# A change to a kernel

A Trainium2 kernel in raw Bass. Each change is traced through the code before it is run; then its result is given, and at the end why.

## The inputs

From the reference program:

~~~python
D_MODEL = 1024
BATCH = 1
SEQ = 512
DEPTH = 2
GRID_W = 64
CTX_LEN = 256
N_MIXERS = 2
N_MLA_LAYERS = (DEPTH + 1) // 2
N_GDN_LAYERS = DEPTH // 2
DEEPNORM_ALPHA = (2.0 * DEPTH) ** 0.25
DEEPNORM_BETA = (8.0 * DEPTH) ** -0.25
N_MOD = 6
LN_EPS = 1e-5
RMS_EPS = 1e-6
MLA_HEADS = D_MODEL // 128
MLA_Q_RANK = D_MODEL // 2
MLA_KV_RANK = D_MODEL // 4
MLA_NOPE = 128
MLA_ROPE = 64
MLA_V = 128
MLA_IN_W = MLA_Q_RANK + MLA_KV_RANK + MLA_ROPE
MLA_SCALE = (MLA_NOPE + MLA_ROPE) ** -0.5
Q_BLOCK = 128
ROPE_THETA = 10000.0
GDN_K_HEADS = D_MODEL // 128
GDN_V_HEADS = 2 * GDN_K_HEADS
GDN_DK = 128
GDN_DV = 128
GDN_KW = GDN_K_HEADS * GDN_DK
GDN_VW = GDN_V_HEADS * GDN_DV
GDN_QKV_W = 2 * GDN_KW + GDN_VW
GDN_IN_W = GDN_QKV_W + GDN_VW + 4 * GDN_V_HEADS
GDN_CONV = 5
CHUNK = 64
D_FF = int(math.ceil(8 * D_MODEL / 3 / 256)) * 256
N_MIXERS_2 = 3
EXPAND = 2
E_WIDTH = EXPAND * D_MODEL
HEAD_DIM = 128
N_Q_HEADS = E_WIDTH // HEAD_DIM
N_KV_HEADS = max(1, N_Q_HEADS // 4)
def setup_inputs(seed=0):
    out = dict(first_inputs(seed))
    for name, value in second_inputs(seed + 1).items():
        if name != "x":
            out[name + "_2"] = value
    return out
def setup_inputs(seed=0):
    import zlib
    import numpy as np
    out = dict(_drawn_inputs(seed))
    spreads = {}
    factors = {'ctx': 3.332,
     'b_mod': 6.288,
     'ln1_b': 4.061,
     'ln2_b': 3.774,
     'mla_q_norm': 8.0,
     'mla_kv_norm': 8.0,
     'gdn_norm': 8.0,
     'ctx_2': 8.0,
     'c_ctx_2': 5.061,
     'ada_b_2': 8.0,
     'attn_w_in_2': 2.947,
     'attn_sink_2': 8.0,
     's5_w_in_2': 4.284,
     's5_lam_re_2': 64.0,
     's5_lam_im_2': 64.0,
     's5_log_step_2': 64.0,
     's5_b_re_2': 64.0,
     's5_b_im_2': 64.0,
     's5_c_re_2': 64.0,
     's5_c_im_2': 64.0,
     's5_d_2': 4.739,
     's5_glu_w_2': 8.0,
     's5_glu_b_2': 64.0}
    for name, (base, spread) in spreads.items():
        noise = np.random.default_rng([zlib.crc32(name.encode()), seed]).standard_normal(out[name].shape)
        drawn = base * np.exp(spread * noise) if base else spread * noise
        out[name] = jnp.asarray(drawn.astype(out[name].dtype))
    for name, factor in factors.items():
        out[name] = (out[name] * factor).astype(out[name].dtype)
    return out
~~~

## The kernel

This version passes the check below. Parts that the changes do not touch are left out, as marked.

~~~python
import numpy as np
import concourse.bass as bass
from concourse import mybir
F32 = mybir.dt.float32
ACT = mybir.ActivationFunctionType
ALU = mybir.AluOpType
AX = mybir.AxisListType
D = 1024
LAT, CTX = 512, 256
T = LAT + CTX
KD = D // 128
GRID_W = 64
# ... lines 13 to 46 left out
        self.hu = f("hu", 2, KD, T)
        self.h, self.u = self.hu[:, 0], self.hu[:, 1]
        self.ring = f("ring", 2, SLOT)
# ... lines 50 to 71 left out
    def sem(self, name):
        self.sems += 1
        got = self.nc.alloc_semaphore(f"{name}_{self.sems}")
        self.live.append(got)
        return got
# ... lines 77 to 93 left out
        order = [p[0] for p in PRODUCTS]
# ... lines 95 to 97 left out
        at = self.first[order[i]]
# ... lines 99 to 102 left out
        return next((kt, per) for n, kt, per in PRODUCTS if n == name)
def stream(c, sp, name, ahead=True, more=None, flat=False):
    at, groups = c.first[name], c.ins["w_" + name].shape[0]
# ... lines 106 to 118 left out
def dense(c, name, x, segs, act, vec=None, act_frees=True, pool=None, vector=None, mods=None, late=None, pe_first=None, settle=None, head=None, start=None):
    nc = c.nc
    kt, per = c.shape_of(name)
    at, groups = c.first[name], c.ins["w_" + name].shape[0]
# ... lines 123 to 203 left out
def dense_tokens(c, name, x, width, out, turn):
    nc = c.nc
    kt, _ = c.shape_of(name)
    at, groups = c.first[name], c.ins["w_" + name].shape[0]
# ... lines 208 to 212 left out
    per = blocks // groups
# ... lines 214 to 274 left out
def dense_seven(c, name, x, n, act, sums, parts, vec=None, act_frees=True, pool=None, mods=None, late=None, head=None,
                ready=None, start=None, settle=None, three=None, over=False, after=None):
    nc = c.nc
    kt, _ = c.shape_of(name)
    q = kt // 2
    at, groups = c.first[name], c.ins["w_" + name].shape[0]
    plain = 1 if head else 0
    sem = lambda what: c.sem(f"{name}_{what}")
# ... lines 283 to 288 left out
    mixed, whole = sem("mixed"), sem("whole")
# ... lines 290 to 295 left out
    col = lambda a, k: a[:, k // 2, 128 * (k % 2):128 * (k % 2) + 128]
    bank = lambda s, j, h: c.P[:, 2 * s + j, 512 * h:512 * h + n]
    landed = lambda g, s: (g - s) * 8 + 16 * ((at + s) // 2 + 1)
    with nc.Block() as block:
# ... lines 300 to 314 left out
        def _(pe):
            mm = nc.tensor.matmul
# ... lines 317 to 477 left out
def dense_big(c, name, x, n, act, sums, parts, three, vec=None, pool=None, mods=None, ready=None, start=None):
    nc = c.nc
    kt, _ = c.shape_of(name)
    q = kt // 2
    cols = 128 * q
    at, w = c.first[name], c.ins["w_" + name]
    groups = w.shape[0] // 2
    zero, odd = at % 2, (at + 1) % 2
    sem = lambda what: c.sem(f"{name}_{what}")
# ... lines 487 to 491 left out
    a11_in, a21_in, mixed, whole = (sem(f) for f in ("a11_in", "a21_in", "mixed", "whole"))
# ... lines 493 to 500 left out
    with nc.Block() as block:
# ... lines 502 to 526 left out
        def _(pe):
            mm = nc.tensor.matmul
# ... lines 529 to 654 left out
class Head:
# ... lines 656 to 658 left out
        self.to = c.h if to is None else to
# ... lines 660 to 665 left out
        h, V = self.c.h, self.c.nc.vector
# ... lines 667 to 672 left out
    def scalar(self, act):
# ... lines 674 to 676 left out
        for k in range(KD):
            act.wait_ge(self.unit, k + 1)
            for e, (a, b) in enumerate(self.parts):
# ... lines 680 to 695 left out
def layer_norm(c, name, width, segs, gain, shift, base=None, conds=(), ctx=None, got=None, head=None, done=None):
# ... lines 697 to 703 left out
    with nc.Block() as block:
# ... lines 705 to 716 left out
        if conds:
            @block.gpsimd
            def _(pool):
                e = len(conds)
                col = lambda x: x.unsqueeze(2).broadcast_to([128, KD, e])
                mods = lambda at: c.mod[:, at:at + KD, conds[0]:conds[0] + e]
                nc.gpsimd.tensor_tensor(c.fold[:, 0, :, 0:e], mods(base + 8), col(c.vec[:, VEC_AT[gain]:VEC_AT[gain] + KD]), ALU.mult)
                nc.gpsimd.tensor_tensor(c.fold[:, 1, :, 0:e], mods(base + 8), col(c.vec[:, VEC_AT[shift]:VEC_AT[shift] + KD]), ALU.mult
# ... lines 725 to 738 left out
        def _(act):
# ... lines 740 to 748 left out
            if conds and head is None:
                act.wait_ge(s["folded"], 2)
                for k in range(KD):
                    act.wait_ge(s["unit"], k + 1)
                    for e, (a, b) in enumerate(segs):
# ... lines 754 to 777 left out
def attention(c, name, rounds, per, window, q, k, v, out, at, scale, rope=None, sink=None):
    nc = c.nc
    ahead, slots = 4, 5
# ... lines 781 to 787 left out
    for i in range(rounds):
        for j in range(per):
            for t in range(T // 128):
                if t >= LAT // 128:
                    tiles = [4, 5]
                elif window:
# ... lines 794 to 798 left out
    S = [c.P[:, 0, :], c.P[:, 1, :]]
# ... lines 800 to 803 left out
    sem = {n: c.sem(f"{name}_{n}") for n in
           ("const", "sinks", "score", "top", "negpeak", "prob", "sinkexp", "total", "inv",
            "unit", "turned", "probT", "o", "ocopied")}
    with nc.Block() as block:
# ... lines 808 to 825 left out
        def _(pe):
# ... lines 827 to 830 left out
            def score(n):
# ... lines 832 to 837 left out
                for a, b, key in segs:
# ... lines 839 to 842 left out
                    if key < LAT:
                        for x in edges:
                            to, of = a + 128 * (x - tiles[0]), 128 * (x - t + 1)
                            last = nc.tensor.matmul(S[n % 2][:, to:to + 128], c.ident[:, :], mask[:, of:of + 128], start=False,
# ... lines 847 to 855 left out
            def value(n):
# ... lines 857 to 860 left out
                for b, key in enumerate(tiles):
# ... lines 862 to 864 left out
            for n in range(U + ahead):
                if n < U:
                    score(n)
                if 0 <= n - ahead + 1 < U:
                    flip(n - ahead + 1)
                if n >= ahead:
                    value(n - ahead)
        @block.scalar
        def _(act):
# ... lines 874 to 889 left out
            for n in range(U + ahead - 1):
                if n >= ahead - 1:
                    copy(n - ahead + 1)
# ... lines 893 to 895 left out
        def _(dve):
# ... lines 897 to 926 left out
            for n in range(U + ahead):
# ... lines 928 to 931 left out
                if n >= ahead:
                    keep(n - ahead)
GDN_STEPS = 6
GDN_CHUNK = [[4, 5, 0, 1, 2, 3], [5, 4, 3, 2, 1, 0]]
def gdn_scratch(c):
    dram = lambda name, *shape: c.nc.dram_tensor(name, shape, F32, kind="Internal").ap()
    c.gdn = {"nt": dram("gdn_nt", 16, 128, 1536), "at": dram("gdn_at", 8, 4, 128, 512), "kt": dram("gdn_kt", 8, 128, 768),
# ... lines 939 to 955 left out
def gdn_prepare(c, qkv, cols, at):
    nc = c.nc
    kt, _ = c.shape_of("gdn_ba")
    first = c.first["gdn_ba"]
    flat = lambda x: x.rearrange("p a b -> p (a b)")
    N = 6 * 32
# ... lines 962 to 975 left out
    S = lambda name: c.sem("gdnprep_" + name)
    landed, mask_in, squared, summed, logged, rooted, scaled, copied, mid, sd, sa, sp_ = (
        S(n) for n in ("landed", "mask_in", "squared", "summed", "logged", "rooted", "scaled", "copied", "mid", "dve", "act", "pe"))
# ... lines 979 to 981 left out
    with nc.Block() as block:
# ... lines 983 to 1005 left out
        def _(act):
# ... lines 1007 to 1009 left out
            nc.scalar.activation(flat(two), flat(two), ACT.Exp).then_inc(sa, 1)
            act.wait_ge(sd, 3)
            nc.scalar.activation(flat(two), flat(two), ACT.Ln).then_inc(sa, 1)
            for h in range(2):
# ... lines 1014 to 1021 left out
                if h == 0:
                    act.wait_ge(sd, 5)
                    nc.scalar.activation(flat(w[2]), flat(w[2]), ACT.Exp)
                    nc.scalar.activation(flat(w[3]), flat(w[3]), ACT.Exp)
                    nc.scalar.activation(flat(w[4]), flat(w[4]), ACT.Exp).then_inc(sa, 1)
        @block.vector
        def _(dve):
# ... lines 1029 to 1055 left out
            for d in range(2):
                V.tensor_tensor(tdh(w[6])[:, :, d, :], a_in[:, :, d, :],
                                rows[:, 1, 16 * d:16 * d + 16].unsqueeze(1).broadcast_to([128, 6, 16]), ALU.add)
                last = V.tensor_scalar(tdh(w[7])[:, :, d, :], b_in[:, :, d, :], 1.0, None, ALU.mult)
            step(last)
            nc.vector.scalar_tensor_tensor(out=flat(w[0]), in0=flat(w[6]), scalar=-1.0, in1=flat(w[6]), op0=ALU.mult, op1=ALU.min)
            step(V.scalar_tensor_tensor(out=flat(w[1]), in0=flat(w[7]), scalar=-1.0, in1=flat(w[7]), op0=ALU.mult, op1=ALU.min))
            dve.wait_ge(sa, 1)
            step(V.tensor_scalar(flat(two), flat(two), 1.0, None, ALU.add))
            dve.wait_ge(sa, 2)
            V.scalar_tensor_tensor(out=flat(w[7]), in0=flat(w[7]), scalar=0.0, in1=flat(w[1]), op0=ALU.min, op1=ALU.subtract)
            step2 = V.scalar_tensor_tensor(out=flat(w[6]), in0=flat(w[6]), scalar=0.0, in1=flat(w[0]), op0=ALU.max, op1=ALU.add)
            step2.then_inc(mid, 1)
            dve.wait_ge(mid, 1)
            step(V.scalar_tensor_tensor(out=w[6], in0=w[6], scalar=-1.0, in1=rows[:, 0, :].unsqueeze(1).broadcast_to([128, 6, 32]),
# ... lines 1071 to 1081 left out
            V.tensor_tensor(flat(w[3]), flat(w[4]), flat(w[2]), ALU.subtract).then_inc(mid, 1)
            dve.wait_ge(mid, 3)
            step(V.tensor_tensor(flat(w[3]), flat(w[3]), flat(w[7]), ALU.add))
# ... lines 1085 to 1091 left out
            V.tensor_scalar(flat(w[5]), flat(w[2]), -1.0, None, ALU.mult).then_inc(mid, 1)
# ... lines 1093 to 1096 left out
def gdn_heads(c, qkv, cols, at, gain):
    nc = c.nc
    flat = lambda x: x.rearrange("p a b -> p (a b)")
    u, stat, ring = (flat(x) for x in (c.u[:, :, :], c.stat[:, :, :], c.ring[:, :, :]))
    tmp = c.tmp[:, :, :, :].rearrange("p a b c -> p (a b c)")
    cut = lambda x, a, n: x[:, a:a + n]
# ... lines 1103 to 1105 left out
    S, R, VW, VN = (cut(u, 3072 + 512 * n, 512).rearrange("p (d v n) -> p d v n", d=2, v=2) for n in range(4))
# ... lines 1107 to 1110 left out
    H = flat(c.h[:, :, :])
    mats = lambda x, w: x.rearrange("p (u n) -> p u n", n=w)
    near, far = ([mats(cut(H, 2304 * n + o, 768), 128) for n in range(2)] for o in (0, 768))
    x_lead, x_tail = ([mats(cut(H, 2304 * n + o, 192), 32) for n in range(2)] for o in (1536, 1728))
    X5 = [mats(cut(H, 2304 * n + 1920, 384), 64) for n in range(2)]
    V5 = mats(cut(ring, 4352, 768), 128)
    V6 = cut(tmp, 2048, 768).rearrange("p (d u n) -> p d u n", d=2, u=6)
    NB = [cut(ring, 1024 * n, 1024)[0:96].rearrange("p (r c) -> p r c", r=32) for n in range(2)]
    XTR = cut(ring, 2048, 1024)[0:96].rearrange("p (r c) -> p r c", r=32)
    prod = cut(ring, 3072, 256)[0:96]
    dvn = lambda x: x.rearrange("p (d v n) -> p d v n", d=2, v=2)
    GT = [dvn(x) for x in (cut(ring, 3328, 512), cut(ring, 3840, 512), cut(tmp, 1536, 512))]
    AT = [c.view(at + 512 * n, 2, 2, 128) for n in range(2)] + [dvn(cut(H, 4608 + 512 * n, 512)) for n in range(2)]
    KT = [c.view(at + 1024 + 768 * n, 6, 128) for n in range(2)]
    ms, rs = c.view(at + 3328, 8), c.view(at + 3336, 8)
    junk = c.view(at + 3344, 128)
    masks = qkv[:, 4:7, LAT:T].rearrange("p m (d n) -> p m d n", d=2)
    tri, strict, minus = masks[:, 0], masks[:, 1], masks[:, 2]
    six = lambda x: x.rearrange("p s v n -> p (s v) n")
    PF = c.P[:, :, :].rearrange("p a b -> p (a b)")
    bank = lambda n, w=512, o=0: PF[:, 512 * n + o:512 * n + o + w]
    PV = PF[:, 0:1536].rearrange("p (v x) -> p v x", v=2)
    PG = PF[:, 0:1536].rearrange("p (t k n) -> p t k n", t=6, k=2)
    PK = PF[:, 1536:1536 + T]
    PD = lambda n: bank(5 + n % 3).rearrange("p (d x) -> p d x", d=2)
    PA, PB, PC = ([bank(2 * k + d) for d in range(2)] for k in range(3))
    places = lambda hh: (bank(6), bank(7)) if hh else (bank(0), bank(1))
    lo, hi = slice(0, 64), slice(64, 128)
    of32 = lambda b: slice(32 * b, 32 * b + 32)
    pair = lambda x: x.rearrange("p (v n) -> p v n", v=2)
    sem = lambda name: c.sem("gdn_" + name)
    vt, vt_k, kt, kt_k, gram, gram_k, gta, gtd, dd, dex, ntd = (
# ... lines 1143 to 1149 stand in the diff
    f5, f5_k, fx, fx_k, f6, f6_k, fy, fy_k = (sem(n) for n in ("v5", "v5_kept", "x5", "x5_kept", "v6", "v6_kept", "x6", "x6_kept"))
    ks, r, vn, vw, vc, sn, st, qs, oq, av, oav = (
        sem(n) for n in ("ks", "r", "vn", "vw", "vc", "sn", "st", "qs", "oq", "av", "oav"))
    msq, mean, root, inv, unit, turn_o, kept_o, made = (
        sem(n) for n in ("msq", "mean", "root", "inv", "unit", "turn_o", "kept_o", "made"))
    per6 = lambda i, s, d: 2 * (6 * i + s) + d + 1
    per5 = lambda i, s, d: 2 * (5 * i + s) + d + 1
    per4 = lambda i, s, d: 2 * (4 * i + s) + d + 1
    chunk = GDN_CHUNK
    col = lambda i, q, s, d, v: cols[:, i, q, chunk[d][s], d, v:v + 1]
    vcols = lambda i, q, s, d: cols[:, i, q, chunk[d][s], d, :]
    value = lambda i, v, t: qkv[:, 16 + 2 * i + v, 128 * t:128 * t + 128]
    order = [(i, s) for i in range(HEADS) for s in range(GDN_STEPS)]
    with nc.Block() as block:
        @block.sync
        def _(sp):
            def fin_load(hh):
# ... lines 1167 to 1171 left out
                nt = c.gdn["nt"][hh].rearrange("p (d u n) -> p d u n", d=2, u=6)
                src = lambda k, d, b: c.gdn[k][i, h, d, :, b, :].rearrange("u (r n) -> r u n", r=32)
                n, done = hh % 2, fin_in[hh % 2]
                for e in range(2):
                    ev, od = of32(2 * e), of32(2 * e + 1)
                    sp.dma_start(near[n][ev, :, od], nt[ev, 0, :, od]).then_inc(done, 16)
                    sp.dma_start(near[n][od, :, ev], nt[od, 1, :, ev]).then_inc(done, 16)
                    sp.dma_start(x_lead[n][ev], src("xa", 0, 2 * e)).then_inc(done, 16)
                    sp.dma_start(x_lead[n][od], src("xb", 1, 2 * e + 1)).then_inc(done, 16)
                    sp.dma_start(x_tail[n][od], src("xb", 0, 2 * e + 1)).then_inc(done, 16)
                    sp.dma_start(x_tail[n][ev], src("xa", 1, 2 * e)).then_inc(done, 16)
                for e in range(2):
                    sp.dma_start(X5[n][of32(e), :, 32 * e:32 * e + 32], src("xa", 0, e)).then_inc(done, 16)
                    sp.dma_start(X5[n][of32(2 + e), :, 32 * e:32 * e + 32], src("xb", 1, 2 + e)).then_inc(done, 16)
                sp.dma_start(far[n][lo, :, hi], nt[lo, 0, :, hi]).then_inc(done, 16)
                sp.dma_start(far[n][hi, :, lo], nt[hi, 1, :, lo]).then_inc(done, 16)
            def diag_load(hh):
                i, h = hh // 2, hh % 2
                sp.wait_ge(xw[i], 32)
                if hh >= 2:
                    sp.wait_ge(vn, per6(*order[3 * (hh - 1) - 1], 1))
                for b in range(4):
                    of = slice(32 * b, 32 * b + 32)
                    for d, k in ((0, "xb"), (1, "xa")):
                        sp.dma_start(six(XT[hh % 2][of, d])[:, :, 32 * b:32 * b + 32],
                                     c.gdn[k][i, h, d, :, b, :].rearrange("u (r n) -> r u n", r=32)).then_inc(xt_in[hh % 2], 16)
            def keep_half(hh):
                i, h = hh // 2, hh % 2
                sp.dma_start(c.gdn["nt"][hh], NT[hh % 2].rearrange("p d s v n -> p (d s v n)")).then_inc(ntw[hh], 16)
                for b in range(4):
                    of = slice(32 * b, 32 * b + 32)
# ... lines 1203 to 1208 stand in the diff
                    sp.dma_start(c.gdn["kt"][i], flat(KT[i % 2])).then_inc(kt_out[i % 2], 16)
                sp.wait_ge(ntd, n + 1)
# ... lines 1211 to 1247 stand in the diff
                    load_kt(i + 2)
            sp.wait_ge(f6, 16)
            sp.dma_start(c.h[:, :, 0:LAT], c.spill[:, :, 0:LAT]).then_inc(h_back, 16)
            sp.wait_ge(kept_o, HEADS)
            c.prefetch(sp, "gdn_ba")
            sp.wait_ge(h_back, 16)
        @block.gpsimd
        def _(pool):
# ... lines 1256 to 1262 left out
            def load(i):
# ... lines 1264 to 1267 left out
                pool.dma_start(NB[i % 2].rearrange("p r c -> p (r c)"), c.gdn["nb"][i].rearrange("h d u b n -> (h d u b) n")
# ... lines 1269 to 1275 left out
            for i in range(HEADS):
                x = NB[i % 2]
                pool.wait_ge(nb_in[i], 16)
                for j in range(1, 31):
                    n = 31 - j
                    y = prod[:, 0:n * j].rearrange("p (r c) -> p r c", r=n)
                    step(P_.tensor_tensor(y, x[:, j + 1:32, j:j + 1].broadcast_to([96, n, j]),
                                          x[:, j:j + 1, 0:j].broadcast_to([96, n, j]), ALU.mult))
# ... lines 1284 to 1290 left out
                for k, of in (("xa", x), ("xb", XTR)):
                    pool.dma_start(c.gdn[k][i].rearrange("h d u b n -> (h d u b) n"), of.rearrange("p r c -> p (r c)")).then_inc(xw[i], 16)
            pool.wait_ge(xw[HEADS - 1], 32)
        @block.tensor
        def _(pe):
            mm = nc.tensor.matmul
            def turns(i):
# ... lines 1298 to 1307 left out
                last.then_inc(kt, 1)
            def grams(i):
                pe.wait_ge(vt_k, 2 * i + 2)
                for t in range(6):
                    keys = qkv[:, 8 + i, 128 * t:128 * t + 128]
                    last = mm(PG[:, t, 0, :], keys, keys, start=True, stop=True)
                    if t < 4:
                        last = mm(PG[:, t, 1, :], keys, qkv[:, i, 128 * t:128 * t + 128], start=True, stop=True)
                last.then_inc(gram, 1)
            def decays(n):
                pe.wait_ge(gta, n + 1)
                pe.wait_ge(gtd, n + 1)
                if n >= 3:
                    pe.wait_ge(made, n - 2)
                for d in range(2):
                    last = mm(PD(n)[:, d, :], strict[:, d, :], GT[n % 3][:, d].rearrange("p v n -> p (v n)"), start=True, stop=True)
                last.then_inc(dd, 1)
            def blocks32(hh):
                n, (F0, F1) = hh % 2, places(hh)
                if hh:
# ... lines 1328 to 1334 stand in the diff
                x = XT[n]
# ... lines 1336 to 1358 stand in the diff
                pe.wait_ge(unit, i + 1)
                for v, to in enumerate((bank(6), bank(7))):
                    for t in range(4):
                        last = nc.tensor.transpose(to[:, 128 * t:128 * t + 128], o_sum[i % 2][:, t, v, :], c.ident[:, :])
                last.then_inc(turn_o, 1)
            turns(0)
            grams(0)
            for i in range(HEADS):
                for s in range(GDN_STEPS):
                    decays(6 * i + s)
                    if i + 1 < HEADS:
                        if s == 2:
                            turns(i + 1)
                        elif s == 5:
                            grams(i + 1)
                    elif s == 2:
                        pe.wait_ge(gram_k, HEADS)
                        blocks32(0)
                    elif s == 3:
                        blocks64(0)
                    elif s == 4:
                        cross64(0)
                    elif s == 5:
                        whole(0)
            pe.wait_ge(made, 48)
            for n, (i, s) in enumerate(order):
                hh, k3 = n // 3, n % 3
                if s:
                    for d in range(2):
                        pe.wait_ge(st, per5(i, s - 1, d))
# ... lines 1389 to 1391 left out
                        mm(PA[d][:, 0:256], qkv[:, 8 + i, 128 * t:128 * t + 128], S[:, d].rearrange("p v n -> p (v n)"),
                           start=True, stop=True).then_inc(ks, 1)
                if hh + 1 < 16:
                    if s == 0:
                        blocks32(hh + 1)
                    elif s == 1:
                        blocks64(hh + 1)
                    elif s == 2:
                        whole(hh + 1)
                    elif s == 4:
# ... lines 1402 to 1404 left out
                    elif s == 5:
# ... lines 1406 to 1408 left out
                for d in range(2):
                    if s:
                        pe.wait_ge(r, per5(i, s - 1, d))
                    elif i:
# ... lines 1413 to 1415 left out
                    for v in range(2):
                        last = mm(PB[d][:, 128 * v:128 * v + 128], XT[hh % 2][:, d, k3, v, :],
                                  R[:, d, v, :] if s else value(i, v, chunk[d][s]), start=True, stop=True)
                    last.then_inc(vn, 1)
                if s >= 2:
                    for d in range(2):
                        t = chunk[d][s]
                        mm(PA[d][:, 256:512], qkv[:, i, 128 * t:128 * t + 128], S[:, d].rearrange("p v n -> p (v n)"),
                           start=True, stop=True).then_inc(qs, 1)
                if s < 5:
                    if s == 0:
                        pe.wait_ge(kt_in[i % 2], 16 * (i // 2 + 1))
                    for d in range(2):
                        pe.wait_ge(vw, per5(i, s, d))
                        mm(PC[d][:, 0:256], KT[i % 2][:, chunk[d][s], :], VW[:, d].rearrange("p v n -> p (v n)"), start=True, stop=True
# ... lines 1431 to 1441 stand in the diff
                        cross64(hh + 1)
                    elif s == 4:
                        blocks64(hh + 1)
                    elif s == 5:
                        whole(hh + 1)
                if s == 3 and i:
                    outward(i - 1)
            pe.wait_ge(fy_k, 16)
            outward(HEADS - 1)
        @block.scalar
        def _(act):
            copy = lambda o, x, **k: nc.scalar.activation(o, x, ACT.Copy, **k)
            def grown(n):
                i, s = order[n]
                if n >= 3:
                    act.wait_ge(dd, n - 2)
                for v in range(2):
                    last = copy(GT[n % 3][:, 0, v, :], tri[:, 0, :], scale=col(i, 5, s, 0, v))
# ... lines 1460 to 1464 left out
            def key_in(i):
                act.wait_ge(kt, i + 1)
                if i >= 2:
                    act.wait_ge(kt_out[i % 2], 16 * (i // 2))
                copy(flat(KT[i % 2]), PK).then_inc(kt_k, 1)
            def decayed(n):
                i, s = order[n]
                act.wait_ge(dd, n + 1)
                for d in range(2):
                    for v in range(2):
                        x = PD(n)[:, d, 128 * v:128 * v + 128]
                        last = nc.scalar.activation(x, x, ACT.Exp, bias=col(i, 0, s, d, v))
                last.then_inc(dex, 1)
            def keep32(hh):
                F0, F1 = places(hh)
                act.wait_ge(f5, hh + 1)
                got = mats(F0[:, 0:192], 32)
                for b in range(4):
                    last = copy(V5[of32(b), :, of32(b ^ 1)], got[of32(b)])
                last.then_inc(f5_k, 1)
            def keep64(hh):
                x, (F0, F1) = XT[hh % 2], places(hh)
                act.wait_ge(fx, hh + 1)
                got = mats(F1[:, 0:192], 32)
                for e in range(2):
                    ev, od = of32(2 * e), of32(2 * e + 1)
                    for d, (to, at_) in enumerate(((ev, od), (od, ev))):
                        copy(six(x[to, d])[:, :, at_], got[to])
                got = mats(F0[:, 192:384], 32)
                copy(X5[hh % 2][32:64, :, 0:32], got[32:64])
                copy(X5[hh % 2][64:96, :, 32:64], got[64:96]).then_inc(fx_k, 1)
            def keep_cross(hh):
                F0, F1 = places(hh)
                act.wait_ge(f6, hh + 1)
                got = mats(F0[:, 0:384], 64)
                copy(V6[hi, 0], got[hi])
                copy(V6[lo, 1], got[lo]).then_inc(f6_k, 1)
            def keep_whole(hh):
                x, (F0, F1) = XT[hh % 2], places(hh)
                act.wait_ge(fy, hh + 1)
                got = mats(F1[:, 0:384], 64)
                copy(six(x[lo, 0])[:, :, hi], got[lo])
                copy(six(x[hi, 1])[:, :, lo], got[hi]).then_inc(fy_k, 1)
# ... lines 1508 to 1512 left out
            for n, (i, s) in enumerate(order):
# ... lines 1514 to 1516 left out
                if i + 1 < HEADS:
                    if s in (2, 3):
                        value_in(i + 1, s - 2)
                    elif s == 4:
                        key_in(i + 1)
                elif s == 2:
                    keep32(0)
                elif s == 3:
                    keep64(0)
                elif s == 4:
                    keep_cross(0)
                elif s == 5:
# ... lines 1529 to 1544 left out
            for n, (i, s) in enumerate(order):
# ... lines 1546 to 1550 left out
                for d in range(2):
                    act.wait_ge(vn, per6(i, s, d))
                    if s < 5:
                        for v in range(2):
                            last = copy(VW[:, d, v, :], PB[d][:, 128 * v:128 * v + 128], scale=col(i, 3, s, d, v))
                        last.then_inc(vw, 1)
                if s >= 2:
                    for d in range(2):
                        copy(VN[:, d], pair(PB[d][:, 0:256])).then_inc(vc, 1)
                if hh + 1 < 16:
                    if s in (0, 4):
                        keep32(hh + 1)
                    elif s == 1:
                        keep64(hh + 1)
                    elif s == 2:
# ... lines 1566 to 1568 left out
                    elif s == 5:
                        keep_cross(hh + 1)
                        keep_whole(hh + 1)
                if i:
                    if s == 0:
                        squares(i - 1, (0, 1))
                    elif s == 1:
                        squares(i - 1, (2, 3))
                    elif s == 2:
                        act.wait_ge(mean, i)
                        nc.scalar.activation(rs, rs, ACT.Sqrt).then_inc(root, 1)
                    elif s == 3:
                        outward(i - 1)
            i = HEADS
            squares(i - 1, range(4))
            act.wait_ge(mean, i)
            nc.scalar.activation(rs, rs, ACT.Sqrt).then_inc(root, 1)
            outward(i - 1)
        @block.vector
        def _(dve):
            V = nc.vector
            tt, stt = V.tensor_tensor, V.scalar_tensor_tensor
            def grown(n):
# ... lines 1592 to 1599 stand in the diff
                    dve.wait_ge(ntd, 6 * i)
                tt(GKM, PG[:, :, 0:1, :].broadcast_to([128, 6, 2, 128]), minus.unsqueeze(1).broadcast_to([128, 6, 2, 128]), ALU.mult)
                tt(QKM, PG[:, 0:4, 1:2, :].broadcast_to([128, 4, 2, 128]), tri.unsqueeze(1).broadcast_to([128, 4, 2, 128]), ALU.mult
                   ).then_inc(gram_k, 1)
                dve.wait_ge(gram_k, i + 1)
            def products(n):
                i, s = order[n]
                hh = n // 3
                dve.wait_ge(dex, n + 1)
                grown_by = PD(n).rearrange("p d (v n) -> p d v n", v=2)
                if s >= 2:
                    m = 4 * i + s - 2
                    if m >= 4:
                        dve.wait_ge(at_out[m % 4], 16 * (m // 4))
                    for d in range(2):
                        tt(AT[m % 4][:, d], grown_by[:, d], QKM[:, chunk[d][s], d:d + 1, :].broadcast_to([128, 2, 128]), ALU.mult)
# ... lines 1616 to 1618 left out
                for d in range(2):
                    last = tt(to[:, d, n % 3], grown_by[:, d], GKM[:, chunk[d][s], d:d + 1, :].broadcast_to([128, 2, 128]), ALU.mult)
# ... lines 1621 to 1627 left out
            for n, (i, s) in enumerate(order):
# ... lines 1629 to 1637 left out
            def normed(i):
# ... lines 1639 to 1642 left out
                tt(x, x, rs.unsqueeze(2).broadcast_to([128, 8, 128]), ALU.mult).then_inc(unit, 1)
            for n, (i, s) in enumerate(order):
                if n == 2:
                    dve.wait_ge(ntw[15], 144)
                if s:
                    for d in range(2):
                        dve.wait_ge(ks, per5(i, s - 1, d))
                        for v in range(2):
                            last = stt(out=R[:, d, v, :], in0=PA[d][:, 128 * v:128 * v + 128], scalar=col(i, 1, s, d, v),
                                       in1=value(i, v, chunk[d][s]), op0=ALU.mult, op1=ALU.add)
                        last.then_inc(r, 1)
                if s >= 2:
                    for d in range(2):
# ... lines 1656 to 1661 left out
                        for v in range(2):
                            src, to = PA[d][:, 256 + 128 * v:384 + 128 * v], o_sum[i % 2][:, t, v, :]
                            if s < 4:
                                last = V.tensor_scalar(to, src, col(i, 2, s, d, v), None, ALU.mult)
                            else:
                                last = stt(out=to, in0=src, scalar=col(i, 2, s, d, v), in1=to, op0=ALU.mult, op1=ALU.add)
                        last.then_inc(oq, 1)
                if s < 5:
                    for d in range(2):
                        dve.wait_ge(sn, per5(i, s, d))
                        if s:
                            dve.wait_ge(st, per5(i, s - 1, d))
                        for v in range(2):
# ... lines 1675 to 1677 left out
                            else:
                                last = stt(out=S[:, d, v, :], in0=S[:, d, v, :], scalar=col(i, 4, s, d, v), in1=src, op0=ALU.mult, op1=ALU.add)
                        last.then_inc(st, 1)
                if s >= 2:
                    for d in range(2):
                        dve.wait_ge(av, per4(i, s - 2, d))
                        dve.wait_ge(oq, per4(i, s - 2, d))
                        to = o_sum[i % 2][:, chunk[d][s]]
                        tt(to, to, pair(PB[d][:, 256:512]), ALU.add).then_inc(oav, 1)
                if i and s == 1:
                    means(i - 1)
                elif i and s == 2:
# ... lines 1690 to 1705 left out
def s5_tables(c, pool, at, first, end):
# ... lines 1707 to 1715 left out
    tt = nc.gpsimd.tensor_tensor
    n = [0]
    def load_b(b, d):
        for part in range(2):
            rows = c.s5["fa"][:, part, 8 * b + 4 * d:8 * b + 4 * d + 4, :].rearrange("r a y -> r (a y)")
            pool.dma_start(fa[:, part, :], rows.unsqueeze(1).broadcast_to([S5_STEP, 16, 512])).then_inc(in_b, 16)
            cols = c.ins["s5_bn"][b, :, 1024 * part + 512 * d:1024 * part + 512 * d + 512]
            pool.dma_start(bn[:, part, :], cols.unsqueeze(0).broadcast_to([S5_STEP, 16, 512])).then_inc(in_b, 16)
# ... lines 1724 to 1737 left out
    def make_b(b, d):
        pool.wait_ge(in_b, 64 * (2 * (b - first) + d + 1))
        flat = prod.rearrange("p a b c -> p (a b c)")[:, 0:512]
        times(b8[:, 0, d, :], flat, bn[:, 0, :], bn[:, 1, :], fa[:, 0, :], fa[:, 1, :], -1)
        times(b8[:, 1, d, :], flat, bn[:, 0, :], bn[:, 1, :], fa[:, 1, :], fa[:, 0, :], 1)
    load_b(first, 0)
    load_c(first)
    for b in range(first, end):
# ... lines 1746 to 1754 left out
        cb = lambda part: cp[:, part].unsqueeze(2).broadcast_to([128, 8, S5_POW, 16])
        pb = lambda part: (pc[:, 72 * part:72 * part + 72].rearrange("p (k e) -> p e k", e=8).unsqueeze(3)
                           .broadcast_to([128, 8, S5_POW, 16]))
# ... lines 1758 to 1766 left out
        fp = lambda part: pc[:, 144 + 8 * part:152 + 8 * part].unsqueeze(2).broadcast_to([128, 8, 32])
# ... lines 1768 to 1773 left out
    for sem, per in ((b8_out, 16), (c9_out, 32), (fb_out, 16)):
        pool.wait_ge(sem, per * (end - first))
def s5_mixer(c):
    nc = c.nc
    NB, H, CH, CX = 16, 8, S5_CHUNKS, S5_CTX
    CL = CH - CX
    at = c.first["s5_in"]
# ... lines 1781 to 1800 left out
    S = lambda name: c.sem("s5_" + name)
    parted, cleared, apart_used = S("parted"), S("cleared"), S("apart_used")
    spilled, const, skipped, in_kept, b_done, b_kept, chain, reloaded = (
        S(n) for n in ("spilled", "const", "skipped", "in_kept", "b_done", "b_kept", "chain", "reloaded"))
# ... lines 1805 to 1815 left out
    with nc.Block() as block:
# ... lines 1817 to 1863 left out
        def _(pool):
# ... lines 1865 to 1887 left out
            for b in range(NB):
# ... lines 1889 to 1891 left out
                for gi in range(8):
                    of = c.s5["e"][b, 16 * gi:16 * gi + 16, 0:128]
                    pool.dma_start(toep[b % 2][:, gi, :], bass.AP(of.tensor, of.offset, [[16, S5_STEP], [240, 16], [1, 128]])
                                   ).then_inc(t_in[b % 2], 16)
        @block.tensor
        def _(pe):
            def project(g):
# ... lines 1899 to 1902 left out
                elif g == 5:
                    pe.wait_ge(b_kept, 8)
                elif g >= 2:
# ... lines 1906 to 1927 left out
            def kernels(b):
# ... lines 1929 to 1933 left out
                for q in range(4):
                    for d, (a, of) in ((1, (0, 16)), (0, (112, 0))):
                        for part in range(2):
                            nc.tensor.matmul(to[32 * q:32 * q + 32, a:a + 128], fb[b % 2][:, part, d, q, :],
                                             c9[b % 2][:, part, d, q, of:of + 128], start=d == 1 and part == 0, stop=False,
# ... lines 1939 to 1941 left out
            def outputs(b):
# ... lines 1943 to 1947 left out
                for d in range(2):
                    pe.wait_ge(parted, 2 * b + d + 1)
                    for q in range(4):
                        for part in range(2):
                            of = 16 * (1 - d)
                            last = nc.tensor.matmul(to[q], c9[b % 2][:, part, d, q, of:of + 128],
# ... lines 1954 to 2049 left out
        def _(dve):
# ... lines 2051 to 2060 left out
            for half in range(2):
                dve.wait_ge(b_kept, H * (half + 1))
                x = states[half]
                for s in range(1, CH - 1):
                    seen = x[:, :, :, s - 1].unsqueeze(1).broadcast_to([128, 2, 2, 64])
# ... lines 2066 to 2080 left out
def mod_finish(c, dve, lo, hi, made, count):
    while lo < hi:
        end = next((n for n in range(lo, hi) if mod_conds(n) != mod_conds(lo)), hi)
# ... lines 2084 to 2096 left out
        lo = end
# ... lines 2098 to 2101 left out
    before = [sum(len(mod_conds(m)) for m in range(lo, n)) for n in range(lo, hi + 1)]
# ... lines 2103 to 2118 left out
class ModStream:
    def __init__(self, c, name, lo, groups, fresh=None, hold=None, each=2):
        self.c, self.lo, self.groups, self.fresh, self.hold, self.each = c, lo, groups, fresh, hold, each
# ... lines 2122 to 2125 left out
    def load(self, sp, g):
# ... lines 2127 to 2129 left out
        for e in range(self.each):
# ... lines 2131 to 2134 left out
            sp.dma_start(self.slots[e], rows_of(self.c.ins["w_mod"], g * self.each + (self.lo + e))).then_inc(self.landed[e], 16)
# ... lines 2136 to 2164 left out
def opening(c, lat, k_rope):
# ... lines 2166 to 2168 left out
    act_fn, V = nc.scalar.activation, nc.vector
    flat = lambda x: x.rearrange("p a b -> p (a b)")
# ... lines 2171 to 2178 left out
    N, K = 128, S5_POW
# ... lines 2180 to 2188 left out
    step, grow, w3, turns, hi, lo, w8 = (take(N) for _ in range(7))
# ... lines 2190 to 2198 left out
    S = lambda name: c.sem("open_" + name)
# ... lines 2200 to 2203 left out
    made, added, shifted, mm, kept = (S(n) for n in ("mod_made", "mod_added", "shifted", "products", "lat_kept"))
# ... lines 2205 to 2208 left out
    with nc.Block() as block:
        @block.sync
        def _(sp):
            x = ins["x"].rearrange("p (k t) -> p k t", k=KD)
            sp.dma_start(flat(conds), ins["conds"][0:1, :].broadcast_to([128, 2 * D])).then_inc(conds_in, 16)
# ... lines 2214 to 2220 left out
            sp.dma_start(flat(raw), ins["s5_lam"]).then_inc(lam_in, 16)
# ... lines 2222 to 2224 left out
            sp.wait_ge(mm, 4)
# ... lines 2226 to 2247 left out
        def _(pe):
# ... lines 2249 to 2251 left out
            for k in range(KD):
                pe.wait_ge(shifted, k + 1)
                for j in range(4):
                    for a, b in BOTH:
                        last = mmul(c.P[:, j, a:b], weights[j][:, 128 * k:128 * k + 128], u[:, k, a:b], start=k == 0, stop=k == KD - 1)
                    if k == KD - 1:
                        last.then_inc(mm, 1)
            def tile(n, segs=BOTH):
# ... lines 2260 to 2264 left out
                if segs[-1][1] == T:
                    last.then_inc(mm, 1)
# ... lines 2267 to 2291 left out
        def _(act):
# ... lines 2293 to 2295 left out
            act_fn(flat(conds), flat(conds), ACT.Silu).then_inc(silu_c, 1)
# ... lines 2297 to 2309 left out
            def keep(n):
                act.wait_ge(mm, n + 1)
# ... lines 2312 to 2328 left out
            act_fn(flat(fc), flat(fc), ACT.Sin, scale=TURN).then_inc(ac, 1)
# ... lines 2330 to 2337 left out
            for n in range(4):
                act.wait_ge(pe_done, n + 1)
                act_fn(flat(turned[:, 4 * n:4 * n + 4, :]), c.P[:, 1, 512 * (n % 2):512 * (n % 2) + 512], ACT.Copy).then_inc(turned_k, 1)
        @block.vector
        def _(dve):
# ... lines 2343 to 2415 left out
            for part in range(2):
                to, of = bdq(fsel[:, :, part, :]), bdq(fnat[:, part])
# ... lines 2418 to 2422 left out
            for part, x in enumerate((pw[:, 0], npim)):
                to = pcs[:, :, 72 * part:72 * part + 72].rearrange("p b (k d q) -> p k b d q", d=2, q=4)
                of = bdq(x)
# ... lines 2426 to 2438 left out
def program(nc, ins, out):
# ... lines 2440 to 2448 left out
        per = 2 if three else c.shape_of(name)[1]
# ... lines 2450 to 2592 left out
    at = 32 * T
# ... lines 2594 to 2599 left out
    def convolved(first, segs):
# ... lines 2601 to 2606 left out
        def short_conv(g, j, ps, tmp):
# ... lines 2608 to 2615 left out
            for sh in (-2, -1, 1, 2):
                for a, b in segs:
                    lo, hi = max(a, a - sh), min(b, b - sh)
# ... lines 2619 to 2682 left out
        at = VEC_AT["s5_glu_b"] + 2 * g + j
# ... lines 2684 to 2694 left out
def blocks(w, per, width=128):
# ... lines 2696 to 2703 left out
def rope_tables():
    row, col = np.arange(LAT) // GRID_W, np.arange(LAT) % GRID_W
# ... lines 2706 to 2789 left out
~~~

## The check

Each version is built for the chip and then run in the instruction-level simulator with its race detector on. The run must end, and the outputs must be finite and agree with the reference within bounds. A version can fail by a data race, a semaphore race, a deadlock, NaN or inf, wrong values, a read of memory that it has not written, or a refusal by the build. The simulator fills memory that was never written with NaN and refuses most reads of bytes that still belong to an earlier tile.

## Change 1, to the kernel above

~~~diff
--- before.py
+++ after.py
@@ -1143,7 +1143,8 @@
         sem(n) for n in ("vt", "vt_kept", "kt", "kt_kept", "gram", "gram_kept", "gt_act", "gt_dve", "d", "d_exp", "nt"))
     ntw = [sem(f"nt_out{n}") for n in range(16)]
     at_out = [sem(f"at_out{n}") for n in range(4)]
-    kt_out, at_in, kt_in, fin_in, xt_in = ([sem(f"{w}{n}") for n in range(2)] for w in ("kt_out", "at_in", "kt_in", "fin_in", "xt_in"))
+    at_in = [sem(f"at_in{n}") for n in range(4)]
+    kt_out, kt_in, fin_in, xt_in = ([sem(f"{w}{n}") for n in range(2)] for w in ("kt_out", "kt_in", "fin_in", "xt_in"))
     nb_in, xw = ([sem(f"{w}{n}") for n in range(8)] for w in ("nb_in", "x_out"))
     chain, turned = sem("solve"), sem("solved")
     zeroed, h_back = sem("zeroed"), sem("h_back")
@@ -1203,6 +1204,18 @@
                     for d, x in ((0, NTT[hh % 2]), (1, NT[hh % 2][:, 1])):
                         sp.dma_start(c.gdn["nb"][i, h, d, :, b, :].rearrange("u (r n) -> r u n", r=32),
                                      six(x[of])[:, :, 32 * b:32 * b + 32]).then_inc(ntw[hh], 16)
+            def load_kt(i):
+                if i >= 2:
+                    sp.wait_ge(sn, per5(i - 2, 4, 1))
+                else:
+                    sp.wait_ge(kt_out[i], 16 * 4)
+                sp.dma_start(flat(KT[i % 2]), c.gdn["kt"][i]).then_inc(kt_in[i % 2], 16)
+            def load_at(m):
+                if m >= 4:
+                    sp.wait_ge(av, 2 * (m - 3))
+                else:
+                    sp.wait_ge(at_out[m], 16 * 8)
+                sp.dma_start(AT[m % 4].rearrange("p d v n -> p (d v n)"), c.gdn["at"][m // 4, m % 4]).then_inc(at_in[m % 4], 16)
             for n, (i, s) in enumerate(order):
                 if s == 0:
                     sp.wait_ge(kt_k, i + 1)
@@ -1211,37 +1224,29 @@
                 if s >= 2:
                     m = 4 * i + s - 2
                     sp.dma_start(c.gdn["at"][i, s - 2], AT[m % 4].rearrange("p d v n -> p (d v n)")).then_inc(at_out[m % 4], 16)
+                if n == 47:
+                    for m in range(3):
+                        load_at(m)
                 if s % 3 == 2:
                     keep_half(n // 3)
                 if (i, s) == (5, 1):
                     sp.wait_ge(zeroed, 1)
                     fin_load(0)
+                elif (i, s) == (5, 4):
+                    diag_load(0)
                 elif (i, s) == (6, 1):
-                    diag_load(0)
-                elif (i, s) == (7, 1):
                     fin_load(1)
-            for n in range(4):
-                sp.wait_ge(at_out[n], 16 * 8)
-            for n in range(2):
-                sp.wait_ge(kt_out[n], 16 * 4)
-            def load_kt(i):
-                if i >= 2:
-                    sp.wait_ge(sn, per5(i - 2, 4, 1))
-                sp.dma_start(flat(KT[i % 2]), c.gdn["kt"][i]).then_inc(kt_in[i % 2], 16)
-            def load_at(m):
-                if m >= 2:
-                    sp.wait_ge(av, 2 * (m - 1))
-                sp.dma_start(AT[m % 2].rearrange("p d v n -> p (d v n)"), c.gdn["at"][m // 4, m % 4]).then_inc(at_in[m % 2], 16)
-            load_kt(0)
-            load_at(0)
-            load_at(1)
+                elif (i, s) == (6, 4):
+                    diag_load(1)
+                elif (i, s) == (7, 3):
+                    load_kt(0)
             load_kt(1)
             for n, (i, s) in enumerate(order):
                 hh = n // 3
-                if s % 3 == 0 and hh + 1 < 16:
+                if s % 3 == 0 and 1 <= hh < 15:
                     diag_load(hh + 1)
-                if s >= 2 and 4 * i + s < 32:
-                    load_at(4 * i + s)
+                if s >= 2 and 4 * i + s + 1 < 32:
+                    load_at(4 * i + s + 1)
                 if s % 3 == 1 and hh + 2 < 16:
                     fin_load(hh + 2)
                 if s == 5 and i + 2 < HEADS:
@@ -1328,7 +1333,9 @@
                     pe.wait_ge(fy_k, hh)
                 pe.wait_ge(fin_in[n], 288 * (hh // 2 + 1))
                 for k in range(6):
-                    last = mm(F0[:, 32 * k:32 * k + 32], near[n][:, k, :], x_lead[n][:, k, :], start=True, stop=True)
+                    for b in range(4):
+                        to = of32(b)
+                        last = mm(F0[to, 32 * k:32 * k + 32], near[n][:, k, to], x_lead[n][:, k, :], start=True, stop=True)
                 last.then_inc(f5, 1)
             def blocks64(hh):
                 n, (F0, F1) = hh % 2, places(hh)
@@ -1336,23 +1343,26 @@
                 pe.wait_ge(f5_k, hh + 1)
                 pe.wait_ge(xt_in[n], 128 * (hh // 2 + 1))
                 for k in range(6):
-                    mm(F1[:, 32 * k:32 * k + 32], V5[:, k, :], x_tail[n][:, k, :], start=True, stop=True)
-                for d in range(2):
-                    of, ahead = of32(1 + d), of32(3 * d)
-                    for k in range(6):
+                    for b in range(4):
+                        to = of32(b)
+                        mm(F1[to, 32 * k:32 * k + 32], V5[:, k, to], x_tail[n][:, k, :], start=True, stop=True)
+                for k in range(6):
+                    for d in range(2):
+                        of, ahead = of32(1 + d), of32(3 * d)
                         last = mm(F0[of, 192 + 32 * k:224 + 32 * k], six(x[:, d])[:, k, of], V5[:, k, ahead], start=True, stop=True)
                 last.then_inc(fx, 1)
             def cross64(hh):
                 n, (F0, F1) = hh % 2, places(hh)
                 pe.wait_ge(fx_k, hh + 1)
                 for k in range(6):
-                    last = mm(F0[:, 64 * k:64 * k + 64], far[n][:, k, :], X5[n][:, k, :], start=True, stop=True)
+                    for to in (hi, lo):
+                        last = mm(F0[to, 64 * k:64 * k + 64], far[n][:, k, to], X5[n][:, k, :], start=True, stop=True)
                 last.then_inc(f6, 1)
             def whole(hh):
                 x, (F0, F1) = XT[hh % 2], places(hh)
                 pe.wait_ge(f6_k, hh + 1)
-                for d, (of, to) in enumerate(((hi, lo), (lo, hi))):
-                    for k in range(6):
+                for k in range(6):
+                    for d, (of, to) in enumerate(((hi, lo), (lo, hi))):
                         last = mm(F1[to, 64 * k:64 * k + 64], V6[:, d, k, :], six(x[:, d])[:, k, of], start=True, stop=True)
                 last.then_inc(fy, 1)
             def outward(i):
@@ -1431,11 +1441,11 @@
                            ).then_inc(sn, 1)
                 if s >= 2:
                     m = 4 * i + s - 2
-                    pe.wait_ge(at_in[m % 2], 16 * (m // 2 + 1))
+                    pe.wait_ge(at_in[m % 4], 16 * (m // 4 + 1))
                     for d in range(2):
                         pe.wait_ge(vc, per4(i, s - 2, d))
                         for v in range(2):
-                            last = mm(PB[d][:, 256 + 128 * v:384 + 128 * v], AT[m % 2][:, d, v, :], VN[:, d, v, :], start=True, stop=True)
+                            last = mm(PB[d][:, 256 + 128 * v:384 + 128 * v], AT[m % 4][:, d, v, :], VN[:, d, v, :], start=True, stop=True)
                         last.then_inc(av, 1)
                 if hh + 1 < 16:
                     if s == 1:
@@ -1592,8 +1602,9 @@
                 i, s = order[n]
                 if n >= 3:
                     dve.wait_ge(dd, n - 2)
-                tt(GT[n % 3][:, 1], tri[:, 1:2, :].broadcast_to([128, 2, 128]),
-                   vcols(i, 5, s, 1).unsqueeze(2).broadcast_to([128, 2, 128]), ALU.mult).then_inc(gtd, 1)
+                for v in range(2):
+                    last = V.tensor_scalar(GT[n % 3][:, 1, v, :], tri[:, 1, :], col(i, 5, s, 1, v), None, ALU.mult)
+                last.then_inc(gtd, 1)
             def masked(i):
                 dve.wait_ge(gram, i + 1)
                 if i:
~~~

### Trace

1. The hunks in order.
 - Semaphores: `at_in` grows from 2 to 4; `kt_out, kt_in, fin_in, xt_in` stay at 2.
 - SP helpers: `load_kt` and `load_at` move up. `AT[m % 4]` replaces `AT[m % 2]`, and waits on `at_out` and `kt_out` sit inside them.
 - SP schedule: loads 0..2 at n == 47, `diag_load(0)` at (5,4), `fin_load(1)` at (6,1), `diag_load(1)` at (6,4), `load_kt(0)` at (7,3). The block of drain waits goes. In the second loop `diag_load` runs for 1 <= hh < 15 and `load_at` runs one ahead of before.
 - `blocks32`, `blocks64`, `cross64`, `whole`: matmuls split by output partitions or reordered; F0, F1.
 - PE `av` matmuls: `at_in[m % 4]`, `AT[m % 4]`.
 - Vector `grown`: one broadcast `tt` becomes two `tensor_scalar`; GT, `gtd`.

2. Coverage of the `load_at` indices. At n = 47, m = 0, 1, 2 are loaded. In the second loop `load_at(4 * i + s + 1)` gives m = 3 at (0,2), 4 at (0,3), 6 at (0,5), 7 at (1,2), 30 at (6,5) and 31 at (7,2). At (7,3) the value is 32 and the guard stops it. Each of 0..31 is loaded once. PE waits `at_in[m % 4]` for `16 * (m // 4 + 1)`: m = 31 waits `at_in[3]` >= 128, and slot 3 gets 8 loads. The counts close.

3. Can a slot be overwritten while its previous occupant is read? `load_at(m)` for m >= 4 waits `av` >= 2(m-3). Use m' completes at `av` = 2m'+2, so m-4 gives 2(m-3). For m = 31 the value is 56, m' = 27. For m < 4 the wait is `at_out[m]` >= 128, which is all eight stores of that slot. That also proves every DRAM tile of residue m written before any later load of that residue. Two loads sharing one `at_in` semaphore are separated by the `av` wait, and PE waited `at_in` before producing that `av`. Within the slots this closes.

4. Do the removed drains leave `kt` uncovered? `load_kt(0)` waits `kt_out[0]` >= 64 (i = 0, 2, 4, 6) at (7,3). `load_kt(1)` waits `kt_out[1]` >= 64 after the (7,0) store. `load_kt(2)` onwards comes later on the same SP queue. This closes.

5. Deadlock on SP? `load_at(4)` at (0,3) needs `av` >= 2, made by m = 0 at n = 2, whose `at_in[0]` came from the load at n = 47. `load_at(31)` at (7,2) needs `av` 56, made at (6,5). The second-phase `diag_load(2)` runs at n = 3 and waits `vn` for order[2]. `diag_load(0)` at (5,4) and `diag_load(1)` at (6,4) wait `xw[0]` >= 32, since both have i = 0. The Pool lines gating that are partly left out. No cycle shows.

6. Early `diag_load` writes into XT: where XT lives and what aliases it is in left-out lines. The SP wait `sp.wait_ge(zeroed, 1)` at (5,1) precedes it. Nothing more can be settled here.

7. Are the split matmuls legal and complete? In `blocks32`, `near[n][:, k, to]` is 128 x 32 and the output is `F0[to, ...]`, partitions 32b..32b+31. Row b of the old output depended only on those stationary columns, so the four pieces rebuild it. The Trainium skill's TensorE page wants the column tile to follow the output's start partition at 0/32/64/96, and all of these do. K stays 128, so no two row tiles share a bank. `start=True` clears bits only, and each output comes from one matmul, so no partial sum is lost. `blocks64` splits in the same way, and `cross64` covers `hi` and `lo`. `whole` is only reordered. `last` remains the last-issued matmul, and matmuls complete in program order. This closes.

8. `grown` on Vector: `col(i, 5, s, 1, v)` is a [128, 1] scalar and `tri[:, 1, :]` is [128, 128]; the product matches the old `vcols` broadcast. `gtd` goes up once per n, on the second instruction. Both writes are on the same in-order engine, to disjoint halves. Legal.

9. Where do the newly used slots live? `AT = [c.view(at + 512 * n, 2, 2, 128) ...] + [dvn(cut(H, 4608 + 512 * n, 512)) for n in range(2)]`, with `H = flat(c.h[:, :, :])`. So AT[2] is H columns 4608..5119 and AT[3] is 5120..5631. Do `near`, `far` and the X buffers overlap them? The highest is 2304 + 1920 + 384 = 4608, so no. But `c.h` is [128, 8, 768] and is written again at the end of SP:
 `sp.wait_ge(f6, 16)`
 `sp.dma_start(c.h[:, :, 0:LAT], c.spill[:, :, 0:LAT]).then_inc(h_back, 16)`.
 For k = 6 that covers flat 4608..5119, which is all of AT[2]. For k = 7 it covers 5376..5887, which overlaps AT[3] at 5376..5631.

10. Does anything hold that DMA until the last AT reads? `f6` is incremented once per `cross64`. The sixteenth is `cross64(15)`. In the PE tail, `if s == 1: cross64(hh + 1)` at n = 43 (hh = 14) issues it, after that trip's `av` part (none for s = 1). So `f6` = 16 belongs to trip (7,1). The PE reads `AT[2]` for m = 30 at (7,4) and `AT[3]` for m = 31 at (7,5), three and four trips later.

11. Other SP waits before it, by hand over the last trips. n = 42: `diag_load(15)` waits `vn` for order[41]. n = 44: `load_at(31)` waits `av` >= 56, the end of m = 27 at (6,5). n = 45..47: the `load_at` guard is false at 32, 33, 34; `diag_load`, `fin_load` and `load_kt` are all out of range. Then comes the `f6` wait. Nothing asks for `av` 62 or 64; `kept_o` and `h_back` are waited only after the DMA has been issued.

12. Before the change, phase two read only `AT[m % 2]`, both in `c.view`, so `f6` needed to cover only the H buffers of the solve. Now the `c.h` reload is unordered with PE's reads of AT[2] and AT[3]. It is also unordered with the write of `load_at(31)`, just issued on the same SP queue. The Trainium skill's DMA page says two DMAs through one queue are not ordered without the completion semaphore, so that is a second race, write against write.

13. Weighing: slot counts, kt, matmul splits and `grown` close; XT aliasing is undecidable here. The reload of `c.h` over AT[2] and AT[3] is certain: no semaphore path orders it after m = 30 and m = 31. Wrong values would also follow, since spill data would stand in for the matrices. With the race detector on, the unordered accesses are expected to be reported first.

Verdict before the run: it fails with a data race (chance of passing: 4 in 100).

### Result

The version failed with a data race.

~~~text
RaceCondition: Single-core race (core 0)
WRITE(hu) without proper synchronization with prior op WRITE(hu) that updates gdn_at_in3_262 to 128, but this WRITE only waited on gdn_at_in3_262 >= 112 since its last clear or decrement (368 increments before that are not counted). Both are SDMA packets (numbered per (queue, engine) ring, over the whole run, in the order their producers registered them): prior is packets on HWDGE queue of SP (qSPDynamicHW) engines 0,1,2,3,4,5,6,7,8,9,10,11,12,13,14,15 (#775 on engine 0); current is packets on HWDGE queue of SP (qSPDynamicHW) engines 0,1,2,3,4,5,6,7,8,9,10,11,12,13,14,15 (#776 on engine 0): sa [cut]
Prior Instruction I-8249 :  SP DMACopy wait:S[gdn_av_308]>=56 out=[dt.float32@hu_set+5120:[[12288, 128], [1, 512]]] in=[dt.float32@gdn_at_set+2031616:[[512, 128], [1, 512]]] queue=qSPDynamicHW mode=Copy oob_is_err=True cce_op=AluOpType.bypass single_packet=False ant_dge_precooked=True  update:S[gdn_at_in3_262]+=16
Current Instruction I-8251 :  SP DMACopy wait:S[gdn_v6_295]>=16 out=[dt.float32@hu_set:[[12288, 128], [768, 8], [1, 512]]] in=[dt.float32@spill_set:[[768, 1024], [1, 1], [1, 512]]] queue=qSPDynamicHW mode=Copy oob_is_err=True cce_op=AluOpType.bypass single_packet=False ant_dge_precooked=False  update:S[gdn_h_back_290]+=16
~~~

## Trying a fix

Steps 9 to 12 found this. `I-8249` is `load_at(31)` into AT[3]; `I-8251` is the `c.h` reload, released by `gdn_v6_295` at 16. The known 112 on `gdn_at_in3_262` belongs to m = 27. Waiting for `av` 64 covers m = 30, m = 31 and their loads.

~~~diff
--- before.py
+++ after.py
@@ -1253,4 +1253,5 @@
                     load_kt(i + 2)
             sp.wait_ge(f6, 16)
+            sp.wait_ge(av, 64)
             sp.dma_start(c.h[:, :, 0:LAT], c.spill[:, :, 0:LAT]).then_inc(h_back, 16)
             sp.wait_ge(kept_o, HEADS)
~~~

`av` rises twice for each of 32 products, so 64 follows the last reads of AT[2] and AT[3]. PE waits for `at_in[3]` at 128 before m = 31, which orders the load's write too. Every load is already issued when SP waits, so no cycle appears in the printed lines. The earlier SP schedule ran without a report before this point; the remaining risk is a later fault hidden by this one or a left-out user of `h_back`. Chance of passing: 90 in 100.

The patched version passed the check.

The run confirms that `sp.wait_ge(av, 64)` closes the reported race and that no hidden fault follows in the simulator; the patched version was not run on a chip. It cures the fault and keeps all of the change. It gives up the overlap of the reload with PE trips (7,2) to (7,5), also for slices k = 0 to 5, which miss slots 2 and 3. Those could be reloaded separately after `f6`.

## Why change 1 failed

Rule: a later DMA on the same queue may write before an earlier one's write has landed; sharing the queue does not order them, a wait on the earlier one's completion semaphore does (the DMA page of the Trainium skill). A chip could be harmed too. The PE reads of `AT[2]` for m = 30 lay open as well. Before the change, the drains `sp.wait_ge(at_out[n], 16 * 8)` covered the stores out of `AT[2]` and `AT[3]`, and phase two used neither slot.

The trace in hindsight. Steps 9 to 12 decided it, and step 12 names the very pair reported. Step 13's "Wrong values would also follow" was not run and depends on timing; the missing order alone is certain. Step 6 rested on left-out lines for XT, and step 5 on partly unseen Pool lines. The patched version, which keeps the early `diag_load` calls and passes, settles both for the simulator, as it does the split matmuls of step 7 and the two `tensor_scalar` instructions of step 8. The PE reads that steps 10 to 12 also name are absent from the message, but the same wait for `av` orders them before the reload.

To carry over. When a change reuses scratch slots in a later phase, find the tensor each slot is cut from and check that the wait before that tensor's reload covers the last new write and read, not only the users it covered before.
